# A change to a kernel

A Trainium2 kernel in raw Bass. Each change is traced through the code before it is run; then its result is given, and at the end why.

## The inputs

From the reference program:

~~~python
D_MODEL = 1024
BATCH = 1
SEQ = 256
DEPTH = 1
GRID_W = 64
CTX_LEN = 256
N_MIXERS = 2
M_HEADS = 4
M_DV = D_MODEL // M_HEADS
M_DK = M_DV // 2
M_CHUNK = 128
M_PROJ = 2 * M_HEADS * M_DK + 2 * M_HEADS * M_DV + 4 * M_HEADS
F_GROUPS = 8
F_GROUP_DIM = D_MODEL // F_GROUPS
FFN_DIM = 2816
CONV_W = 3
EPS = 1e-6
PLE_DIM = 256
MIX_WIDTH = D_MODEL
GDN_WIDTH = D_MODEL // 2
GDN_HEAD_DIM = 128
GDN_HEADS = GDN_WIDTH // GDN_HEAD_DIM
FOX_WIDTH = MIX_WIDTH - GDN_WIDTH
FOX_HEAD_DIM = 64
FOX_HEADS = FOX_WIDTH // FOX_HEAD_DIM
CONV_WIDTH = 4
CHUNK = 64
Q_BLOCK = 128
D_FF = -(-8 * D_MODEL // (3 * 256)) * 256
IN_SIZES = [3 * GDN_WIDTH, GDN_WIDTH, GDN_HEADS, GDN_HEADS, 3 * FOX_WIDTH, FOX_HEADS]
D_IN = sum(IN_SIZES)
IN_SPLITS = [sum(IN_SIZES[:i + 1]) for i in range(len(IN_SIZES) - 1)]
_drawn_inputs = setup_inputs
def setup_inputs(seed=0):
    out = dict(first_inputs(seed))
    for name, value in second_inputs(seed + 1).items():
        if name != "x":
            out[name + "_2"] = value
    return out
def setup_inputs(seed=0):
    import zlib
    import numpy as np
    out = dict(_drawn_inputs(seed))
    spreads = {}
    factors = {'ffn_conv_b': 6.832, 'ple_norm_w_2': 4.374}
    for name, (base, spread) in spreads.items():
        noise = np.random.default_rng([zlib.crc32(name.encode()), seed]).standard_normal(out[name].shape)
        drawn = base * np.exp(spread * noise) if base else spread * noise
        out[name] = __import__('jax').numpy.asarray(drawn.astype(out[name].dtype))
    for name, factor in factors.items():
        out[name] = (out[name] * factor).astype(out[name].dtype)
    return out
~~~

## The kernel

This version passes the check below. Parts that the changes do not touch are left out, as marked.

~~~python
from contextlib import ExitStack
import concourse.bass as bass
from concourse import mybir
F32 = mybir.dt.float32
F32R = mybir.dt.float32r
ALU = mybir.AluOpType
ACT = mybir.ActivationFunctionType
AX_X = mybir.AxisListType.X
P = 128
T = 256
TT = T // P
D = 1024
KD = D // P
NB = 512
# ... lines 15 to 17 left out
MH, DK, DV = 4, 128, 256
FF = 2816
KF = FF // P
# ... lines 21 to 26 left out
FOX_ORDER = (0, 2, 1, 3)
FH, FD = 8, 64
# ... lines 29 to 34 stand in the diff
    groups, split, at = [], [], {}
    def add(w, k0, nk, c0, ncol, consumer="split"):
        if consumer == "split":
            split.append(len(groups))
        groups.append((w[k0 * P:(k0 + nk) * P, c0:c0 + ncol].rearrange("(k p) n -> p k n", p=P), nk, ncol, consumer))
    def block(name, w, c0, nk=KD, ada_after=()):
# ... lines 41 to 77 left out
        tiles("gdn", w_in, 2 * j * P)
# ... lines 79 to 91 left out
    for n in range(2):
        block("down2", I["w_down_2"][0], n * NB, KF)
    at["ple_p"] = [len(split)]
    add(I["w_ple_proj_2"][0], 0, 2, 0, D)
# ... lines 96 to 109 stand in the diff
            if name not in sems:
# ... lines 111 to 128 stand in the diff
            before = 0
            for stage, n in FAMILY[kind]:
                if stage == name:
                    return before
                before += n
        def sb(scope, name, shape, dt=F32):
            return scope.enter_context(nc.sbuf_tensor(name, shape, dt))
        ps = ctx.enter_context(nc.psum_tensor("ps", [P, 8, NB], F32))
# ... lines 137 to 141 left out
        yg = full[:].rearrange("p k t -> p (k t)").rearrange("p (t n) -> p t n", t=TT)
        h_hi = sb(ctx, "h_hi", [P, KD, T], F32R)
        h_lo = sb(ctx, "h_lo", [P, KD, T], F32R)
        ident = sb(ctx, "ident", [P, P])
# ... lines 146 to 150 left out
        diag = sb(ctx, "diag", [P, 2 * TT, P])
# ... lines 152 to 155 left out
        for name, src in VEC:
# ... lines 157 to 161 left out
        def pcol(name, k):
            return cols[:, bass.ds(col[name] + k, 1)]
# ... lines 164 to 167 left out
        mod2 = sb(ctx, "mod2", [P, 2 * KD])
        mhalf = sb(ctx, "mhalf", [P, 16])
        ss = sb(ctx, "ss", [P, 64])
        rstd = sb(ctx, "rstd", [P, 64])
        junk = sb(ctx, "junk", [P, D])
        tmp = sb(ctx, "tmp", [P, 2, NB])
        with ExitStack() as b1:
            gp1 = sb(b1, "gp1", [P, D])
            gp2 = sb(b1, "gp2", [P, D])
# ... lines 177 to 208 left out
                bias = sb(mx, "bias", [P, 2, NB])
# ... lines 210 to 226 left out
                act_lo = sb(fs, "act_lo", [P, KF, T], F32R)
# ... lines 228 to 282 left out
            pgate = sb(b3, "pgate", [P, TT, D])
        raw_in = [S(f"raw_in{i}") for i in range(RING)]
        hi_ready, lo_ready, group_used = S("hi_ready"), S("lo_ready"), S("group_used")
# ... lines 286 to 302 left out
        def chained(eng, name):
            count = [0]
            def link(ins):
                count[0] += 1
                ins.then_inc(S(name), 1)
                eng.wait_ge(S(name), count[0])
# ... lines 309 to 316 left out
        def _(sp):
# ... lines 318 to 329 left out
            def loads(name, w, halves):
                def step(r, u):
# ... lines 332 to 335 left out
                    for half, c0 in enumerate(starts):
                        s, later = in_round(at[name][2 * u + half], r)
                        sp.wait_ge(lo_ready, s - RING + 1 + 2 * ROUND * later)
                        sp.dma_start(raw_view(split[s]), w[:, bass.ds(c0, 2 * P)].rearrange("(k p) n -> p k n", p=P))\
                            .then_inc(raw_in[split[s] % RING], 16)
                rounds(sp, step)
            first, last = split[at["up"][0]], split[at["up"][-1]]
# ... lines 343 to 345 left out
            loads("up", I["ffn_up_w"][0], (FF, 0))
            for g in range(last + 1, first2):
                load(g)
            loads("gate_up", I["w_gate_up_2"][0], (0, FF))
# ... lines 350 to 362 stand in the diff
            link = chained(pool, "pool_chain")
            def rms_scale(name, c0, n, width, halves=False, apart=TT):
                s = ss[:, c0:c0 + n]
                if halves:
                    link(pool.tensor_tensor(s, s, ss[:, c0 + apart:c0 + apart + n], ALU.add))
                link(pool.tensor_scalar(s, s, 1.0 / width, EPS, ALU.mult, ALU.add))
                pool.tensor_tensor(rstd[:, c0:c0 + n], s, mhalf[:, 0:n], ALU.pow).then_inc(S("rstd"), 1)
# ... lines 370 to 374 left out
            keep(ident[:], ALU.not_equal, [[-1, P]], 1, fill=1.0).then_inc(S("const_ready"), 1)
# ... lines 376 to 419 left out
            weighted_keys(2)
            weighted_keys(3)
# ... lines 422 to 439 stand in the diff
                pool.tensor_tensor(full[:, pair, :], h_hi[:, pair, :].bitcast(F32), h_lo[:, pair, :].bitcast(F32), ALU.add)\
                    .then_inc(S("full_ready"), 1)
            pool.wait_ge(S("x_upd"), 8)
# ... lines 443 to 450 left out
            pool.tensor_tensor(level[:, 0, :], level[:, 0, :], ident[:], ALU.subtract).then_inc(S("level_ready"), 1)
            for i in range(4):
# ... lines 453 to 456 left out
                pool.tensor_tensor(rstd[:, c], s, mhalf[:, 0:GH], ALU.pow).then_inc(S("rstd_l2"), 1)
# ... lines 458 to 485 left out
                    level_of(i + 1)
# ... lines 487 to 497 stand in the diff
        @block.scalar
        def _(act):
            s_next = [0]
            def hi_until(n):
                while s_next[0] < min(n, n_split):
                    s = s_next[0]
                    raw_arrived(act, split[s])
                    if s >= RING:
                        act.wait_ge(group_used, s - RING + 1)
                    act.copy(part_view(w_hi, s), raw_view(split[s])).then_inc(hi_ready, 1)
                    s_next[0] += 1
            def hi_ahead(s0, r, u):
                s, r = in_round(s0 + 2 * u, r)
                raw_arrived(act, split[s], r)
                act.wait_ge(group_used, s - RING + 1 + 2 * ROUND * r)
                act.copy(part_view(w_hi, s), raw_view(split[s])).then_inc(hi_ready, 1)
            def load(dst, src, sem_name):
                act.dma_start(dst, src).then_inc(S(sem_name), 16)
            n_sums = [0]
            def sum_sq(src, c):
# ... lines 518 to 544 stand in the diff
            act.wait_ge(S("vec_T"), 1)
            act.activation(cpad[:, :, 0:2], ps[:, 7, 0:2 * KD].rearrange("p (c k) -> p k c", c=2), ACT.Silu)\
                .then_inc(S("c_ready"), 1)
            load(ctx_tok, I["ctx"][0].rearrange("(t p) n -> p t n", p=P), "ctx_in")
# ... lines 549 to 557 left out
            for i in range(4):
                act.wait_ge(S("tr"), i + 1)
# ... lines 560 to 602 left out
            for h in range(MH):
                act.wait_ge(S("qk_T"), h + 1)
                bank = ps[:, 5 + h % 2, :]
# ... lines 606 to 645 left out
            hi_until(14)
            gate_o(0)
            gate_o(1)
# ... lines 649 to 660 stand in the diff
                j = ROUND * r + u
                act.wait_ge(group_used, U0 + 2 * j + 1)
                act.wait_ge(S("act_full"), j + 1)
                for f in range(2):
                    k = 2 * j + f
                    act.activation(cv[:, u, f, :], ps[:, 2 * u, f * T:(f + 1) * T], ACT.Identity,
                                   bias=pcol("conv_b", k), scale=pcol("conv_w", KF + k)).then_inc(S("conv_mid"), 1)
# ... lines 668 to 671 left out
                act.wait_ge(S("act_full"), ROUND + j + 1)
# ... lines 673 to 682 stand in the diff
            load(wsm[:, :, 8:16], I["w_in_2"][0][:, f0:f0 + FH].rearrange("(k p) n -> p k n", p=P), "small_in")
# ... lines 684 to 690 stand in the diff
                s = at["gdn"][j]
                hi_until(s + 3)
                act.wait_ge(group_used, s + 1)
                for f in range(2):
                    act.activation(r5[:, 2 * j + f, :], ps[:, j % 2, f * T:(f + 1) * T], ACT.Copy,
                                   scale=pcol("conv2", 36 + 2 * j + f)).then_inc(S("conv2_mid"), 1)
# ... lines 697 to 703 left out
            act.activation(sp2[:], sp2[:], ACT.Exp, scale=-1.0).then_inc(S("gate_exp"), 1)
# ... lines 705 to 708 left out
            def fsum_out(i):
                act.wait_ge(S("fsum_mm"), i + 1)
                act.activation(neg_c[:, 2 * i:2 * i + 2, :], ps[:, 7, :].rearrange("p (b t) -> p b t", b=2), ACT.Copy,
                               scale=-1.0).then_inc(S("neg_c_out"), 1)
# ... lines 713 to 823 left out
            def mix_hi(i):
                act.wait_ge(S("tr"), base("tr", "mix") + i + 1)
                k = 2 * MIX_PAIRS[i]
                dst, src = h_hi[:, k:k + 2, :], ps[:, 2 + i, :].rearrange("p (f t) -> p f t", f=2)
                if i < 2:
                    act.copy(dst, src).then_inc(S("hi"), 1)
                else:
                    act.activation(dst, src, ACT.Copy, scale=pcol("gdn_norm", 0)).then_inc(S("hi"), 1)
# ... lines 832 to 837 left out
            for t in range(TT):
                act.wait_ge(S("o_mm"), t + 1)
                for h in range(GH):
# ... lines 841 to 853 stand in the diff
                j = ROUND * r + u
                act.wait_ge(group_used, V0 + 2 * j + 1)
                act.wait_ge(S("act_full"), base("act_full", "gate_up") + j + 1)
# ... lines 857 to 860 left out
                act.wait_ge(S("act_full"), base("act_full", "gate_up") + ROUND + j + 1)
                act.copy(act2_hi[:, bass.ds(2 * j, 2), :], actf2[:, u]).then_inc(S("act_hi_ready"), 1)
            rounds(act, gate_up_step)
            s_next[0] = V0 + 2 * PAIRS + 3
# ... lines 865 to 877 stand in the diff
                    i = TT * n + t
                    if t == 0:
                        act.wait_ge(S("ple_mm"), n + 1)
                    else:
                        act.wait_ge(group_used, at["ple_g"][n] + 2)
# ... lines 883 to 889 stand in the diff
            s_next, a_next = [0], [0]
            def ada2_group():
                i = a_next[0]
                v, n, half = i // 4, i // 2 % 2, i % 2
# ... lines 894 to 906 left out
            def lo_until(n):
                while s_next[0] < min(n, n_split):
                    s = s_next[0]
                    while a_next[0] < len(ada2) and ada2[a_next[0]] < split[s]:
                        ada2_group()
                    dve.wait_ge(hi_ready, s + 1)
                    dve.tensor_tensor(part_view(w_lo, s), raw_view(split[s]), part_view(w_hi, s).bitcast(F32),
                                      ALU.subtract).then_inc(lo_ready, 1)
                    s_next[0] += 1
            def lo_ahead(s0, r, u):
                s, r = in_round(s0 + 2 * u, r)
                dve.wait_ge(hi_ready, s + 1 + 2 * ROUND * r)
                dve.tensor_tensor(part_view(w_lo, s), raw_view(split[s]), part_view(w_hi, s).bitcast(F32),
# ... lines 920 to 953 stand in the diff
                    dve.wait_ge(group_used, at[name][n] + nk)
                    c = slice(n * NB, (n + 1) * NB)
                    for t in range(TT):
                        dve.tensor_tensor(x[:, t, c], x[:, t, c], ps[:, 4 + 2 * n + t, :], ALU.add).then_inc(S("x_upd"), 1)
# ... lines 958 to 960 left out
            def first_diagonals(c):
                dve.wait_ge(S("rstd"), c + 1)
                for t in (TT * c, TT * c + 1):
                    dve.tensor_scalar(diag[:, t, :], ident[:], rstd[:, t:t + 1], None, ALU.mult).then_inc(S("diag"), 1)
# ... lines 965 to 968 left out
            for i in range(4):
                dve.wait_ge(S("tr"), 4 + i + 1)
# ... lines 971 to 982 left out
            gain = cols[:, col["pre_mix"]:col["pre_mix"] + KD].unsqueeze(2).to_broadcast([P, KD, 2])
# ... lines 984 to 986 left out
            for i, (lo, src, pair) in enumerate(first_pairs(h_lo, c_lo)):
# ... lines 988 to 995 left out
                if i:
                    lo, src, hi, pair = pending[i - 1]
                    dve.wait_ge(S("hi"), i)
                    lo_part(lo[:, pair, :], src[:, pair, :], hi[:, pair, :], "hT")
            lo, src, hi, pair = pending[-1]
# ... lines 1001 to 1108 left out
            def gated_head(h):
                dve.wait_ge(S("so_ready"), 4)
                dve.wait_ge(S("rstd"), base("rstd", "head") + h + 1)
                for t in range(TT):
                    c = slice(h * DV, (h + 1) * DV)
                    r = SS["head"] + TT * h + t
                    dve.scalar_tensor_tensor(ymix[:, t, c], hsum[:, t, c], rstd[:, r:r + 1], so[:, t, c], ALU.mult, ALU.mult)\
                        .then_inc(S("y1_ready"), 1)
# ... lines 1117 to 1127 left out
            link(dve.tensor_tensor(mod2[:], ps[:, 2, 0:2 * KD], bias2, ALU.add))
            dve.scalar_tensor_tensor(mod2[:, KD:], mod2[:, KD:], 1.0, cols[:, col["pre_ffn"]:col["pre_ffn"] + KD],
                                     ALU.add, ALU.mult).then_inc(S("mods_out"), 1)
            head_out(2)
# ... lines 1132 to 1147 stand in the diff
            dve.sem_inc(S("act_full"), ROUND)
            lo_until(U0 + 3)
            def up_step(r, u):
# ... lines 1151 to 1163 left out
                dve.wait_ge(group_used, U0 + 2 * j + 2)
# ... lines 1165 to 1168 left out
                lo_part(act_lo[:, pair, :], actf[:, u], act_hi[:, pair, :], "act_lo")
            rounds(dve, up_step)
            s_next[0] = U0 + 2 * PAIRS + 3
# ... lines 1172 to 1184 stand in the diff
                dve.wait_ge(S("conv2_mid"), 2 * j + 2)
                for f in (2 * j, 2 * j + 1):
# ... lines 1187 to 1306 left out
            A0 = at["att_out"][0]
# ... lines 1308 to 1325 left out
            def mix_lo(i):
# ... lines 1327 to 1331 left out
                else:
                    dve.scalar_tensor_tensor(h_lo[:, pair, :], src, pcol("gdn_norm", 0), h_hi[:, pair, :].bitcast(F32),
                                             ALU.mult, ALU.subtract).then_inc(S("hT"), 1)
# ... lines 1335 to 1340 left out
            for t in range(TT):
                dve.wait_ge(S("ss"), base("ss", "gdn") + GH * (t + 1))
                link(dve.tensor_tensor(og[:, t, :], ps[:, (0, 6)[t], :], zs[:, t, :], ALU.mult))
                dve.wait_ge(S("rstd"), base("rstd", "gdn") + t + 1)
                c = SS["gdn"] + GH * t
                dve.tensor_tensor(heads(mix[:, t, 0:GH * GD]), heads(og[:, t, :]), per_head(rstd[:, c:c + GH]), ALU.mult)\
# ... lines 1347 to 1362 stand in the diff
            def gate_up_step(r, u):
                j = ROUND * r + u
                lo_ahead(V0 + 3, r, u)
                dve.wait_ge(S("silu_ready"), PAIRS + j + 1)
                dve.wait_ge(group_used, V0 + 2 * j + 2)
# ... lines 1368 to 1374 left out
            dve.wait_ge(S("p_T"), 1)
            dve.tensor_copy(pT[:].rearrange("p k t -> p (k t)"), ps[:, 6, :]).then_inc(S("pT_ready"), 1)
# ... lines 1377 to 1385 stand in the diff
                for t in range(TT):
                    i = TT * n + t
                    c = slice(n * NB, (n + 1) * NB)
                    dve.wait_ge(S("sig_ready"), i + 1)
                    link(dve.tensor_tensor(pgate[:, t, c], pgate[:, t, c], tmp[:, i % 2, :], ALU.mult))
                    dve.tensor_tensor(x[:, t, c], x[:, t, c], pgate[:, t, c], ALU.add).then_inc(S("x_upd"), 1)
            dve.wait_ge(S("last_in"), 32)
            for t in range(TT):
                dve.wait_ge(S("rstd"), base("rstd", "final") + t + 1)
                dve.scalar_tensor_tensor(pgate[:, t, :], x[:, t, :], rstd[:, SS["final"] + t:SS["final"] + t + 1], gp3[:], ALU.mult, ALU.mult)\
                    .then_inc(S("result"), 1)
        @block.tensor
        def _(pe):
# ... lines 1399 to 1407 left out
            def weights(s):
                pe.wait_ge(lo_ready, s + 1)
                return part_view(w_hi, s), part_view(w_lo, s)
            def token_group(s, g0, nk, source, ready=None):
                a_hi, a_lo, t, bank = source
                hi, lo = part_view(w_hi, s), part_view(w_lo, s)
                tok = slice(t * P, (t + 1) * P)
                k0 = 4 * (s - g0)
                for i, k in enumerate(range(k0, min(k0 + 4, nk))):
                    if ready is not None:
                        ready(k, t)
# ... lines 1419 to 1427 stand in the diff
                            free(i)
                        ins = token_group(s, g0, nk, source, ready)
                        if done is not None and s == last and i < len(sources) - 1:
                            ins.then_inc(S(done), 1)
# ... lines 1432 to 1462 stand in the diff
                n = src.shape[0]
                return pe.transpose(dst, src, ident[0:n, 0:n])
            X0, X1 = (h_hi, h_lo, 0), (h_hi, h_lo, 1)
# ... lines 1466 to 1469 left out
            flip(ps[:, 7, 0:2 * KD], c_rows[:]).then_inc(S("vec_T"), 1)
            def ada1_group(i):
                n, half = i // 2, i % 2
# ... lines 1473 to 1487 left out
            def first_transposed(c, i):
                if c:
                    pe.wait_ge(S("x_out"), i + 1)
                for k in (2 * i, 2 * i + 1):
                    for t in range(TT):
                        if i == 0 and k == 0:
                            pe.wait_ge(S("diag"), TT * c + t + 1)
                        dst = ps[:, 2 + i, k % 2 * T + t * P:k % 2 * T + (t + 1) * P]
# ... lines 1496 to 1623 left out
            def outputs(h):
# ... lines 1625 to 1628 left out
                for d in range(2):
                    pr = prob[:, h, d, :]
                    for t in range(TT):
                        dst = ps[:, 4 + 2 * d + t, 0:DV + 1]
# ... lines 1633 to 1649 left out
            token_block(at["o"][0], [(*X0, 0), (*X1, 1)], free=lambda i: pe.wait_ge(S("v_done"), 4 + i + 1),
                        after_first=lambda: scores(3))
            out_states(0)
            mark("o1")
            token_block(at["o"][1], [(*X0, 2), (*X1, 3)], free=lambda i: pe.wait_ge(S("v_done"), 6 + i + 1),
                        after_first=lambda: out_states(2))
# ... lines 1656 to 1667 left out
            outputs(3)
# ... lines 1669 to 1693 stand in the diff
                pe.wait_ge(ada2_used, len(ada2))
# ... lines 1695 to 1709 stand in the diff
                for t in range(TT):
# ... lines 1711 to 1713 left out
                ins.then_inc(S("sgate_mm"), 1)
# ... lines 1715 to 1721 stand in the diff
                    ins = flip(ps[:, bank, h * GD:(h + 1) * GD], r5[:, 4 * i + h, t * P:(t + 1) * P])
# ... lines 1723 to 1733 left out
            def forget_sums(i):
# ... lines 1735 to 1738 left out
                for b in range(2):
                    f0, f1 = (lf2[:, t, 2 * i + b:2 * i + b + 1].to_broadcast([P, P]) for t in range(TT))
                    c = b * T
                    pe.matmul(ps[:, 7, c:c + P], f0, s_le_t[:], start=True, stop=True)
# ... lines 1743 to 1749 stand in the diff
                elif m == 2:
                    pe.wait_ge(S("fox_v_out"), TT)
# ... lines 1752 to 1758 stand in the diff
            gdn_tiles(1)
# ... lines 1760 to 1801 left out
            def by_token(name, t):
                g0 = at[name][0]
# ... lines 1804 to 1914 left out
            def mix_pair(i):
# ... lines 1916 to 1925 left out
                ins.then_inc(S("tr"), 1)
            def att_out(i, t):
                half, n = i // 2, i % 2
                k0 = 2 * MIX_PAIRS[2 * half]
                hi, lo = weights(at["att_out"][0] + i)
                tok = slice(t * P, (t + 1) * P)
                for kk in range(GH):
                    if n == 0 and t == 0 and kk % 2 == 0:
                        pe.wait_ge(S("hT"), base("hT", "mix") + 2 * half + kk // 2 + 1)
                    ins = mm3(ps[:, OUT_BANKS[n][t], :], (h_hi[:, k0 + kk, tok], h_lo[:, k0 + kk, tok]),
# ... lines 1936 to 1941 stand in the diff
            pe.wait_ge(S("u_out"), 1)
            for h in range(GH):
                hs = slice(h * GD, (h + 1) * GD)
# ... lines 1945 to 1964 left out
            att_out(0, 1)
            att_out(1, 0)
# ... lines 1967 to 1980 stand in the diff
            for k in range(2):
                for t in range(TT):
                    ins = flip(ps[:, 6, k * T + t * P:k * T + (t + 1) * P], p_tok[:, t, k * P:(k + 1) * P])
# ... lines 1984 to 1989 left out
            hi, lo = weights(s)
            for n in range(2):
                for t in range(TT):
                    for k in range(2):
                        tok, c = slice(t * P, (t + 1) * P), slice(n * NB, (n + 1) * NB)
                        ins = mm3(ps[:, 2 * n + t, :], (p_hi[:, k, tok], p_lo[:, k, tok]), (hi[:, k, c], lo[:, k, c]),
# ... lines 1996 to 2002 stand in the diff
                token_block(at["ple_g"][n], [(*X0, 2 * n), (*X1, 2 * n + 1)], ready=hT("norm5") if n == 0 else None,
                            done="ple_mm")
# ... lines 2005 to 2023 left out
~~~

## The check

Each version is built for the chip and then run in the instruction-level simulator with its race detector on. The run must end, and the outputs must be finite and agree with the reference within bounds. A version can fail by a data race, a semaphore race, a deadlock, NaN or inf, wrong values, a read of memory that it has not written, or a refusal by the build. The simulator fills memory that was never written with NaN and refuses most reads of bytes that still belong to an earlier tile. The race detector takes semaphore waits and drains, with what follows from them, as order. Queue order serves between TensorE's matmuls and transposes, except in the row-tile case below; on another engine it does not order a compute instruction's write after an earlier compute instruction's read, whatever the distance. It also counts as data races, when nothing orders them, two engines on one PSUM bank and 32-partition quadrant, reads included; two matmuls from different row tiles of one tiling mode into one bank and quadrant; and two Pool instructions in which different Q7 cores both read or both write the same 16 partitions, the cores being counted from each operand's start partition. A wait on an engine's compute instruction covers its earlier compute instructions. Most reads of SBUF or PSUM bytes last written under another tensor's name are refused, padding included.

## Change 1, to the kernel above

~~~diff
--- before.py
+++ after.py
@@ -29,6 +29,7 @@
 PLE = 256
 LEVELS = (2, 4, 8, 16, 32, 64)
 FOX_STEPS = ((1, None), (2, None), (3, 4), (5, 6), (7, 8), (9, None))
+NORM_BANKS = {"norm2": (0, 1, 6, 7), "norm3": (0, 1, 2, 3), "norm4": (0, 4, 5, 6), "norm5": (4, 5, 6, 7)}
 MIX_PAIRS = (2, 3, 0, 1)
 NEG = -1.0e30
 def plan_groups(I):
@@ -96,14 +97,11 @@
     for n in range(2):
         block("ple_g", I["w_ple_gate_2"][0], n * NB)
     return groups, split, at
-def two_blocks(nc, I, out, STOP=None):
+def two_blocks(nc, I, out):
     groups, split, at = plan_groups(I)
     ada1 = [g for g, x in enumerate(groups) if x[3] == "ada1"]
     ada2 = [g for g, x in enumerate(groups) if x[3] == "ada2"]
     n_split = len(split)
-    last_group = {"A": split[at["o"][1] + 1], "B": split[at["mix_out"][1] + 1], "D": split[at["down"][1] + 5],
-                  "E": split[at["att_out"][0] + 3], None: len(groups) - 1}[STOP]
-    n_split = sum(1 for g in split if g <= last_group)
     with ExitStack() as ctx:
         sems = {}
         def S(name):
@@ -111,18 +109,19 @@
                 sems[name] = ctx.enter_context(nc.semaphore(name))
             return sems[name]
         FAMILY = {
-            "ss": (("norm1", 4), ("head", 8), ("post1", 4), ("norm2", 4), ("post2", 4), ("norm3", 4), ("gdn", 8),
-                   ("norm4", 4), ("norm5", 4), ("final", 4)),
-            "rstd": (("norm1", 2), ("head", 4), ("post1", 1), ("norm2", 1), ("post2", 1), ("norm3", 1), ("gdn", 2),
-                     ("norm4", 1), ("norm5", 1), ("final", 2)),
+            "ss": (("norm1", 4), ("head", 8), ("post1", 8), ("post2", 8), ("gdn", 8), ("norm4", 4), ("norm5", 4),
+                   ("final", 4)),
+            "rstd": (("norm1", 2), ("head", 4), ("post1", 4), ("post2", 4), ("gdn", 2), ("norm4", 2), ("norm5", 2),
+                     ("final", 2)),
+            "t0_done": (("mix_out", 1), ("down", 1), ("att_out", 1)),
             "diag": (("norm1", 4), ("norm2", 2), ("norm3", 2), ("norm4", 2), ("norm5", 2)),
         }
         FAMILY["act_full"] = (("up", ROUND + PAIRS), ("gate_up", ROUND + PAIRS))
         for kind in ("conv_mid", "conv_done", "silu_ready", "act_hi_ready", "act_lo"):
             FAMILY[kind] = (("up", PAIRS), ("gate_up", PAIRS))
-        for kind in ("tr", "hi", "hT"):
-            FAMILY[kind] = tuple((name, KD // 2 if name == "mix" else KD)
-                                 for name in ("norm1", "y1", "norm2", "norm3", "mix", "norm4", "norm5"))
+        for kind, n in (("tr", KD // 2), ("hi", KD), ("hT", KD)):
+            FAMILY[kind] = (("norm1", KD), ("y1", n), ("norm2", n), ("norm3", n), ("mix", KD // 2), ("norm4", n),
+                            ("norm5", n))
         SS = {"norm1": 0, "head": 4, "post1": 12, "norm2": 16, "post2": 20, "norm3": 24, "l2": 28, "gdn": 44,
               "norm4": 52, "norm5": 56, "final": 60}
         def base(kind, name):
@@ -350,13 +349,8 @@
             for g in range(last2 + 1, len(groups)):
                 load(g)
             for t in range(TT):
-                if STOP:
-                    if STOP != "A":
-                        sp.wait_ge(S("x_upd"), {"B": 4, "D": 8, "E": 12}[STOP])
-                    sp.dma_start(out[0, t * P:(t + 1) * P, :], x[:, t, :]).then_inc(S("out_done"), 16)
-                else:
-                    sp.wait_ge(S("result"), t + 1)
-                    sp.dma_start(out[0, t * P:(t + 1) * P, :], pgate[:, t, :]).then_inc(S("out_done"), 16)
+                sp.wait_ge(S("result"), t + 1)
+                sp.dma_start(out[0, t * P:(t + 1) * P, :], pgate[:, t, :]).then_inc(S("out_done"), 16)
             sp.wait_ge(S("out_done"), 16 * TT)
         @block.gpsimd
         def _(pool):
@@ -422,18 +416,14 @@
             for h in range(MH):
                 pool.wait_ge(S("ss"), base("ss", "head") + TT * (h + 1))
                 rms_scale("head", SS["head"] + TT * h, TT, DV)
-            pool.wait_ge(S("ss"), base("ss", "post1") + 4)
-            rms_scale("post1", SS["post1"], TT, D, halves=True)
-            if STOP == "B":
-                return
-            pool.wait_ge(S("ss"), base("ss", "norm2") + 4)
-            rms_scale("norm2", SS["norm2"], TT, D, halves=True)
-            pool.wait_ge(S("ss"), base("ss", "post2") + 4)
-            rms_scale("post2", SS["post2"], TT, D, halves=True)
-            if STOP == "D":
-                return
-            pool.wait_ge(S("ss"), base("ss", "norm3") + 4)
-            rms_scale("norm3", SS["norm3"], TT, D, halves=True)
+            def post_norm(post, norm):
+                for t in range(TT):
+                    pool.wait_ge(S("ss"), base("ss", post) + 3 * (t + 1))
+                    rms_scale(post, SS[post] + t, 1, D, halves=True)
+                    pool.wait_ge(S("ss"), base("ss", post) + 3 * (t + 1) + 2)
+                    rms_scale(norm, SS[norm] + t, 1, D, halves=True)
+            post_norm("post1", "norm2")
+            post_norm("post2", "norm3")
             for i in range(4):
                 pair = slice(2 * i, 2 * i + 2)
                 pool.wait_ge(S("hT"), base("hT", "norm3") + 2 * i + 2)
@@ -487,11 +477,10 @@
             for t in range(TT):
                 pool.wait_ge(S("ss"), base("ss", "gdn") + GH * (t + 1))
                 rms_scale("gdn", SS["gdn"] + GH * t, GH, GD)
-            if STOP == "E":
-                return
-            for name in ("norm4", "norm5"):
-                pool.wait_ge(S("ss"), base("ss", name) + 4)
-                rms_scale(name, SS[name], TT, D, halves=True)
+            for name, counts in (("norm4", (2, 4)), ("norm5", (3, 4))):
+                for t in range(TT):
+                    pool.wait_ge(S("ss"), base("ss", name) + counts[t])
+                    rms_scale(name, SS[name] + t, 1, D, halves=True)
             for t in range(TT):
                 pool.wait_ge(S("ss"), base("ss", "final") + TT + t + 1)
                 rms_scale("final", SS["final"] + t, 1, D, halves=True)
@@ -518,27 +507,33 @@
                 n_sums[0] += 1
                 act.activation(junk[:, 0:src.shape[-1]], src, ACT.Square, accum_out=ss[:, c:c + 1]).then_inc(S("ss"), 1)
                 act.wait_ge(S("ss"), n_sums[0])
-            def norm(name, updates, by_token):
-                for i in range(4):
-                    t, n = (i // 2, i % 2) if by_token else (i % 2, i // 2)
-                    act.wait_ge(S("x_upd"), updates + i + 1)
-                    sum_sq(x[:, t, n * NB:(n + 1) * NB], SS[name] + TT * n + t)
-            def post(name, product):
+            def norm_half(name, updates, i, t, n):
+                act.wait_ge(S("x_upd"), updates + i + 1)
+                sum_sq(x[:, t, n * NB:(n + 1) * NB], SS[name] + TT * n + t)
+            def post_norm(post, norm, product, bank0, updates):
                 for n in range(2):
                     done = at[product][n] + at[product][1] - at[product][0]
-                    hi_until(done + 2)
-                    act.wait_ge(group_used, done)
+                    hi_until(done + 2 - n)
                     for t in range(TT):
-                        sum_sq(ps[:, 4 + 2 * n + t, :], SS[name] + TT * n + t)
-            def hi_T(name, bank0=0, scale=None, shift=None):
-                for k in range(KD):
-                    act.wait_ge(S("tr"), base("tr", name) + k + 1)
-                    src = ps[:, bank0 + k % 4, 0:T]
-                    if shift is None:
-                        ins = act.activation(h_hi[:, k, :], src, ACT.Copy, scale=scale(k))
-                    else:
-                        ins = act.activation(h_hi[:, k, :], src, ACT.Identity, scale=scale(k), bias=shift(k))
-                    ins.then_inc(S("hi"), 1)
+                        if n == 1 and t == 0:
+                            act.wait_ge(S("t0_done"), base("t0_done", product) + 1)
+                        else:
+                            act.wait_ge(group_used, done)
+                        sum_sq(ps[:, bank0 + 2 * n + t, :], SS[post] + TT * n + t)
+                        if n == 1:
+                            for half in range(2):
+                                norm_half(norm, updates, 2 * t + half, t, half)
+                hi_until(done + 2)
+            def hi_T(name, banks, scale, shift=None, pairs=range(KD // 2)):
+                for i in pairs:
+                    act.wait_ge(S("tr"), base("tr", name) + i + 1)
+                    for k in (2 * i, 2 * i + 1):
+                        src = ps[:, banks[i], k % 2 * T:(k % 2 + 1) * T]
+                        if shift is None:
+                            ins = act.activation(h_hi[:, k, :], src, ACT.Copy, scale=scale(k))
+                        else:
+                            ins = act.activation(h_hi[:, k, :], src, ACT.Identity, scale=scale(k), bias=shift(k))
+                        ins.then_inc(S("hi"), 1)
             load(c_rows[KD:, :], I["c_ctx"].rearrange("(k p) -> k p", p=P), "c_in")
             load(x[:], I["x"][0].rearrange("(t p) n -> p t n", p=P), "x_in")
             act.wait_ge(S("const_ready"), 1)
@@ -649,12 +644,9 @@
             hi_until(15)
             for h in range(MH):
                 head_squares(h)
-            hi_T("y1", scale=lambda k: pcol("m_norm", k))
-            post("post1", "mix_out")
-            if STOP == "B":
-                return
-            norm("norm2", 0, True)
-            hi_T("norm2", scale=lambda k: mod2[:, KD + k:KD + k + 1], shift=lambda k: mod2[:, k:k + 1])
+            hi_T("y1", (0, 1, 0, 1), lambda k: pcol("m_norm", k))
+            post_norm("post1", "norm2", "mix_out", 2, 0)
+            hi_T("norm2", NORM_BANKS["norm2"], scale=lambda k: mod2[:, KD + k:KD + k + 1], shift=lambda k: mod2[:, k:k + 1])
             U0 = at["up"][0]
             hi_until(U0 + 3)
             def up_step(r, u):
@@ -673,10 +665,7 @@
                 act.copy(act_hi[:, bass.ds(2 * j, 2), :], actf[:, u]).then_inc(S("act_hi_ready"), 1)
             rounds(act, up_step)
             s_next[0] = U0 + 2 * PAIRS + 3
-            post("post2", "down")
-            if STOP == "D":
-                return
-            norm("norm3", 4, True)
+            post_norm("post2", "norm3", "down", 4, 4)
             load(wsm[:, :, 0:8], I["w_in_2"][0][:, 4 * GH * GD:4 * GH * GD + 2 * GH].rearrange("(k p) n -> p k n", p=P),
                  "small_in")
             f0 = 4 * GH * GD + 2 * GH + 3 * FH * FD
@@ -684,7 +673,7 @@
             load(gprm[:, 0:4], I["dt_bias_2"][0].partition_broadcast(P), "small_in")
             load(gprm[:, 4:8], I["a_log_2"][0].partition_broadcast(P), "small_in")
             load(gprm[:, 8:16], I["fox_f_bias_2"][0].partition_broadcast(P), "small_in")
-            hi_T("norm3", scale=lambda k: pcol("attn_norm", k))
+            hi_T("norm3", NORM_BANKS["norm3"], lambda k: pcol("attn_norm", k))
             G0 = at["gdn"][0]
             hi_until(G0 + 3)
             def gdn_mid(j):
@@ -841,13 +830,13 @@
                     sum_sq(ps[:, (0, 6)[t], h * GD:(h + 1) * GD], SS["gdn"] + GH * t + h)
             mix_hi(2)
             mix_hi(3)
+            hi_until(at["att_out"][0] + 5)
+            for i in range(4):
+                norm_half("norm4", 8, i, i // 2, i % 2)
             hi_until(at["att_out"][0] + 6)
-            if STOP == "E":
-                return
-            norm("norm4", 8, False)
             load(p_tok[:], I["p_2"][0, 0].rearrange("(t p) n -> p t n", p=P), "last_in")
             load(gp3[:], I["final_norm_w_2"].partition_broadcast(P), "last_in")
-            hi_T("norm4", scale=lambda k: pcol("ffn_norm", k))
+            hi_T("norm4", NORM_BANKS["norm4"], lambda k: pcol("ffn_norm", k))
             V0 = at["gate_up"][0]
             hi_until(V0 + 3)
             def gate_up_step(r, u):
@@ -865,13 +854,14 @@
             act.wait_ge(S("pT_ready"), 1)
             act.copy(p_hi[:], pT[:]).then_inc(S("p_hi"), 1)
             hi_until(at["down2"][1] + 6 + 2)
-            norm("norm5", 12, False)
+            for i in range(4):
+                norm_half("norm5", 12, i, i % 2, i // 2)
             hi_until(at["ple_p"][0] + 3)
             act.wait_ge(group_used, at["ple_p"][0] + 1)
             for n in range(2):
                 for t in range(TT):
                     bank_out(pgate[:, t, n * NB:(n + 1) * NB], 2 * n + t, "p_out")
-            hi_T("norm5", 4, scale=lambda k: pcol("ple_norm", k))
+            hi_T("norm5", NORM_BANKS["norm5"], lambda k: pcol("ple_norm", k))
             for n in range(2):
                 hi_until(at["ple_g"][n] + 4)
                 for t in range(TT):
@@ -883,7 +873,8 @@
                     if i >= 2:
                         act.wait_ge(S("x_upd"), 16 + i - 1)
                     bank_out(tmp[:, i % 2, :], i, "sig_ready", ACT.Sigmoid)
-            norm("final", 16, False)
+            for i in range(4):
+                norm_half("final", 16, i, i % 2, i // 2)
         @block.vector
         def _(dve):
             link = chained(dve, "dve_chain")
@@ -920,34 +911,36 @@
                                   ALU.subtract).then_inc(lo_ready, 1)
             def lo_part(lo, src, hi, want):
                 dve.tensor_tensor(lo, src, hi.bitcast(F32), ALU.subtract).then_inc(S(want), 1)
-            def transposed(name, scale, shift=None, bank0=0):
+            def transposed(name, banks, scale, shift=None):
                 for k in range(KD):
-                    dve.wait_ge(S("hi"), base("hi", name) + k + 1)
-                    src, hi = ps[:, bank0 + k % 4, 0:T], h_hi[:, k, :].bitcast(F32)
+                    dve.wait_ge(S("hi"), base("hi", name) + k // 2 * 2 + 2)
+                    src, hi = ps[:, banks[k // 2], k % 2 * T:(k % 2 + 1) * T], h_hi[:, k, :].bitcast(F32)
                     if shift:
                         link(dve.tensor_scalar(full[:, k, :], src, scale(k), shift(k), ALU.mult, ALU.add))
                         ins = dve.tensor_tensor(h_lo[:, k, :], full[:, k, :], hi, ALU.subtract)
                     else:
                         ins = dve.scalar_tensor_tensor(h_lo[:, k, :], src, scale(k), hi, ALU.mult, ALU.subtract)
                     ins.then_inc(S("hT"), 1)
-            def diagonal(name):
-                dve.wait_ge(S("rstd"), base("rstd", name) + 1)
-                for t in range(TT):
-                    c = SS[name] + t
-                    dve.tensor_scalar(diag[:, t, :], ident[:], rstd[:, c:c + 1], None, ALU.mult).then_inc(S("diag"), 1)
-            def post_residual(name, gain):
-                for n in range(2):
-                    for t in range(TT):
-                        dve.wait_ge(S("ss"), base("ss", name) + TT * n + t + 1)
-                        c = slice(n * NB, (n + 1) * NB)
-                        link(dve.tensor_tensor(yg[:, t, c], ps[:, 4 + 2 * n + t, :], gain[:, c], ALU.mult))
-                dve.wait_ge(S("rstd"), base("rstd", name) + 1)
-                for t in range(TT):
+            def diagonal(name, t, count):
+                dve.wait_ge(S("rstd"), count)
+                c = SS[name] + t
+                dve.tensor_scalar(diag[:, t, :], ident[:], rstd[:, c:c + 1], None, ALU.mult).then_inc(S("diag"), 1)
+            def post_norm(post, norm, gain, bank0):
+                def gained(n, t, count):
+                    dve.wait_ge(S("ss"), base("ss", post) + count)
+                    c = slice(n * NB, (n + 1) * NB)
+                    link(dve.tensor_tensor(yg[:, t, c], ps[:, bank0 + 2 * n + t, :], gain[:, c], ALU.mult))
+                gained(0, 0, 1)
+                gained(0, 1, 2)
+                for t in range(TT):
+                    gained(1, t, 3 * (t + 1))
+                    dve.wait_ge(S("rstd"), base("rstd", post) + 2 * t + 1)
                     for n in range(2):
                         c = slice(n * NB, (n + 1) * NB)
-                        r = SS[name] + t
+                        r = SS[post] + t
                         dve.scalar_tensor_tensor(x[:, t, c], yg[:, t, c], rstd[:, r:r + 1], x[:, t, c], ALU.mult, ALU.add)\
                             .then_inc(S("x_upd"), 1)
+                    diagonal(norm, t, base("rstd", post) + 2 * t + 2)
             def residual(name, nk):
                 for n in range(2):
                     lo_until(at[name][n] + nk + 2)
@@ -1132,16 +1125,13 @@
             lo_until(15)
             gated_head(0)
             gated_head(1)
+            gated_head(2)
             head_out(3)
-            gated_head(2)
             gated_head(3)
-            transposed("y1", lambda k: pcol("m_norm", k))
-            lo_until(at["mix_out"][1] + 4)
-            post_residual("post1", gp1)
-            if STOP == "B":
-                return
-            diagonal("norm2")
-            transposed("norm2", lambda k: mod2[:, KD + k:KD + k + 1], lambda k: mod2[:, k:k + 1])
+            transposed("y1", (0, 1, 0, 1), lambda k: pcol("m_norm", k))
+            lo_until(at["mix_out"][1] + 3)
+            post_norm("post1", "norm2", gp1, 2)
+            transposed("norm2", NORM_BANKS["norm2"], lambda k: mod2[:, KD + k:KD + k + 1], lambda k: mod2[:, k:k + 1])
             def up_half(u):
                 return ps[:, 2 * u + 1, :].rearrange("p (f t) -> p f t", f=2)
             U0 = at["up"][0]
@@ -1172,13 +1162,9 @@
             lo_until(at["down"][1] + 2)
             dve.wait_ge(S("ada_sum"), 3)
             times_gate(0, gp2)
-            lo_until(at["down"][1] + 6)
-            post_residual("post2", gp2)
-            if STOP == "D":
-                return
             lo_until(at["down"][1] + 6 + 1)
-            diagonal("norm3")
-            transposed("norm3", lambda k: pcol("attn_norm", k))
+            post_norm("post2", "norm3", gp2, 4)
+            transposed("norm3", NORM_BANKS["norm3"], lambda k: pcol("attn_norm", k))
             G0 = at["gdn"][0]
             def gdn(j):
                 lo_until(at["gdn"][j] + 3)
@@ -1347,16 +1333,18 @@
                     .then_inc(S("mix_ready"), 1)
             mix_lo(2)
             mix_lo(3)
-            for n in range(2):
-                lo_until(A0 + 5 + n)
-                dve.wait_ge(group_used, A0 + 3 + n)
-                c = slice(n * NB, (n + 1) * NB)
-                for t in range(TT):
+            lo_until(A0 + 5)
+            for t in range(TT):
+                if t == 0:
+                    dve.wait_ge(S("t0_done"), base("t0_done", "att_out") + 1)
+                else:
+                    dve.wait_ge(group_used, A0 + 4)
+                for n in range(2):
+                    c = slice(n * NB, (n + 1) * NB)
                     dve.tensor_tensor(x[:, t, c], x[:, t, c], ps[:, OUT_BANKS[n][t], :], ALU.add).then_inc(S("x_upd"), 1)
-            if STOP == "E":
-                return
-            diagonal("norm4")
-            transposed("norm4", lambda k: pcol("ffn_norm", k))
+            for t in range(TT):
+                diagonal("norm4", t, base("rstd", "norm4") + t + 1)
+            transposed("norm4", NORM_BANKS["norm4"], lambda k: pcol("ffn_norm", k))
             V0 = at["gate_up"][0]
             dve.sem_inc(S("act_full"), ROUND)
             lo_until(V0 + 3)
@@ -1377,9 +1365,9 @@
             dve.wait_ge(S("p_hi"), 1)
             lo_part(p_lo[:], pT[:], p_hi[:], "p_lo")
             residual("down2", 6)
-            lo_until(at["ple_p"][0] + 3)
-            diagonal("norm5")
-            transposed("norm5", lambda k: pcol("ple_norm", k), bank0=4)
+            for t in range(TT):
+                diagonal("norm5", t, base("rstd", "norm5") + t + 1)
+            transposed("norm5", NORM_BANKS["norm5"], lambda k: pcol("ple_norm", k))
             lo_until(n_split)
             dve.wait_ge(S("p_out"), 4)
             for n in range(2):
@@ -1419,9 +1407,10 @@
                     ins = mm3(ps[:, bank, :], (a_hi[:, k, tok], a_lo[:, k, tok]), (hi[:, i, :], lo[:, i, :]),
                               k == 0, k == nk - 1)
                 return ins
-            def token_block(g0, sources, nk=KD, after_first=None, ready=None, free=None, done=None):
+            def token_block(g0, sources, nk=KD, after_first=None, ready=None, free=None, done=None, tail=None):
                 last = g0 + (nk + 3) // 4 - 1
-                for s in range(g0, last + 1):
+                together = range(g0, last - 1 if tail else last + 1)
+                for s in together:
                     weights(s)
                     for i, source in enumerate(sources):
                         if free is not None and s == g0:
@@ -1432,31 +1421,37 @@
                     ins.then_inc(group_used, 1)
                     if after_first is not None and s == g0:
                         after_first()
-            def feature_tiles(s, bank, r=0):
+                if tail:
+                    for i, source in enumerate(sources):
+                        for s in (last - 1, last):
+                            weights(s)
+                            ins = token_group(s, g0, nk, source, ready)
+                            if i == len(sources) - 1:
+                                ins.then_inc(group_used, 1)
+                            elif s == last:
+                                ins.then_inc(S("t0_done"), 1)
+            def feature_tiles(s, bank, r=0, ready=None):
                 s, r = in_round(s, r)
                 pe.wait_ge(lo_ready, s + 1 + 2 * ROUND * r)
                 hi, lo = part_view(w_hi, s), part_view(w_lo, s)
                 for f in range(2):
                     fs_ = slice(f * P, (f + 1) * P)
                     for k in range(KD):
+                        if ready is not None and f == 0:
+                            ready(k)
                         ins = mm3(ps[:, bank, f * T:(f + 1) * T], (hi[:, k, fs_], lo[:, k, fs_]),
                                   (h_hi[:, k, :], h_lo[:, k, :]), k == 0, k == KD - 1)
                 ins.then_inc(group_used, 1)
-            def transposed(name, src, by_diag, bank0=0, ready=None):
-                for k in range(KD):
-                    if k >= 4:
-                        pe.wait_ge(S("hT"), base("hT", name) + k - 3)
-                    if ready is not None:
-                        ready(k)
-                    for t in range(TT):
-                        if by_diag and k == 0:
-                            pe.wait_ge(S("diag"), base("diag", name) + t + 1)
-                        dst = ps[:, bank0 + k % 4, t * P:(t + 1) * P]
-                        if by_diag:
-                            ins = pe.matmul(dst, src[:, t, k * P:(k + 1) * P], diag[:, t, :], start=True, stop=True)
-                        else:
-                            ins = pe.transpose(dst, src[:, t, k * P:(k + 1) * P], ident[:])
-                    ins.then_inc(S("tr"), 1)
+            def transposed(name):
+                for t in range(TT):
+                    pe.wait_ge(S("diag"), base("diag", name) + t + 1)
+                    for k in range(KD):
+                        dst = ps[:, NORM_BANKS[name][k // 2], k % 2 * T + t * P:k % 2 * T + (t + 1) * P]
+                        ins = pe.matmul(dst, x[:, t, k * P:(k + 1) * P], diag[:, t, :], start=True, stop=True)
+                        if t == TT - 1 and k % 2:
+                            ins.then_inc(S("tr"), 1)
+            def pair_of(name):
+                return lambda k: pe.wait_ge(S("hT"), base("hT", name) + max(k + 1, 2))
             def hT(name):
                 return lambda k, t: pe.wait_ge(S("hT"), base("hT", name) + k + 1) if t == 0 else None
             def flip(dst, src):
@@ -1669,25 +1664,33 @@
             mark("gv+out23")
             pe.wait_ge(S("o_done"), 4)
             pe.wait_ge(S("mods_out"), 3)
-            transposed("y1", ymix, False, ready=lambda k: pe.wait_ge(S("y1_ready"), TT * (k // 2 + 1)))
+            def y_pair(h):
+                pe.wait_ge(S("y1_ready"), TT * (h + 1))
+                if h >= 2:
+                    pe.wait_ge(S("hT"), base("hT", "y1") + 2 * (h - 1))
+                for f in range(2):
+                    for t in range(TT):
+                        k = 2 * h + f
+                        ins = flip(ps[:, h % 2, f * T + t * P:f * T + (t + 1) * P], ymix[:, t, k * P:(k + 1) * P])
+                ins.then_inc(S("tr"), 1)
+            for h in range(MH - 1):
+                y_pair(h)
+            token_block(at["mix_out"][0], [(*X0, 2), (*X1, 3)], ready=hT("y1"), after_first=lambda: y_pair(MH - 1))
             mark("mix_out")
             pe.wait_ge(S("h_sum"), 2 * MH)
-            for n in range(2):
-                token_block(at["mix_out"][n], [(*X0, 4 + 2 * n), (*X1, 5 + 2 * n)], ready=hT("y1") if n == 0 else None)
-            if STOP == "B":
-                return
+            token_block(at["mix_out"][1], [(*X0, 4), (*X1, 5)], tail="t0_done")
             def ffn(name, norm):
-                pe.wait_ge(S("hT"), base("hT", norm) + KD)
                 def step(r, u):
                     pe.wait_ge(S("act_full"), base("act_full", name) + ROUND * r + u + 1)
                     for half in range(2):
-                        feature_tiles(at[name][2 * u + half], 2 * u + half, r)
+                        feature_tiles(at[name][2 * u + half], 2 * u + half, r, pair_of(norm) if u == half == 0 else None)
                 rounds(pe, step)
             def second(name, first, hi, lo, before_last=None):
                 pe.wait_ge(S("act_full"), base("act_full", first) + PAIRS + ROUND - 2)
                 for n in range(2):
                     token_block(at[name][n], [(hi, lo, 0, 4 + 2 * n), (hi, lo, 1, 5 + 2 * n)], nk=KF,
-                                ready=lambda k, t: pe.wait_ge(S("act_lo"), base("act_lo", first) + k // 2 + 1) if not n and not t else None)
+                                ready=lambda k, t: pe.wait_ge(S("act_lo"), base("act_lo", first) + k // 2 + 1) if not n and not t else None,
+                                tail="t0_done" if n and name == "down" else None)
                     if n == 0 and before_last is not None:
                         before_last()
             def gate2():
@@ -1695,15 +1698,13 @@
                 pe.wait_ge(S("act_full"), ROUND + PAIRS)
                 gate_vector(3, 0)
             mark("norm2")
-            transposed("norm2", x, True)
+            transposed("norm2")
             mark("up")
             ffn("up", "norm2")
             mark("down")
             second("down", "up", act_hi, act_lo, gate2)
-            if STOP == "D":
-                return
             mark("norm3")
-            transposed("norm3", x, True)
+            transposed("norm3")
             def small_gates():
                 pe.wait_ge(S("full_ready"), 4)
                 pe.wait_ge(S("small_in"), 16 * 7)
@@ -1715,7 +1716,7 @@
             def gdn_tiles(j):
                 if j >= 2:
                     pe.wait_ge(S("conv2_done"), 2 * (j - 1))
-                feature_tiles(at["gdn"][j], j % 2)
+                feature_tiles(at["gdn"][j], j % 2, ready=pair_of("norm3") if j == 0 else None)
             def to_tokens(i, t, bank):
                 pe.wait_ge(S("conv2_silu"), 4 * i + 4)
                 for h in range(GH):
@@ -1743,7 +1744,6 @@
                     pe.matmul(ps[:, 7, c + P:c + T], f0, ones[:], start=True, stop=False)
                     ins = pe.matmul(ps[:, 7, c + P:c + T], f1, s_le_t[:], start=False, stop=True)
                 ins.then_inc(S("fsum_mm"), 1)
-            pe.wait_ge(S("hT"), base("hT", "norm3") + 4)
             def fox_tiles(m):
                 if m < 2:
                     pe.wait_ge(S("conv2_done"), 8 + 2 * (m + 1))
@@ -1752,7 +1752,6 @@
                 else:
                     pe.wait_ge(S("fox_T"), 2 * m)
                 feature_tiles(at["fox"][m], m if m < 2 else 3)
-            pe.wait_ge(S("hT"), base("hT", "norm3") + KD)
             mark("gdn")
             gdn_tiles(0)
             small_gates()
@@ -1936,6 +1935,8 @@
                               (hi[:, kk, :], lo[:, kk, :]), half == 0 and kk == 0, half == 1 and kk == GH - 1)
                 if t == TT - 1:
                     ins.then_inc(group_used, 1)
+                elif i == 3:
+                    ins.then_inc(S("t0_done"), 1)
             mix_pair(0)
             mix_pair(1)
             pe.wait_ge(S("k_dec_ready"), 1)
@@ -1967,14 +1968,11 @@
             mix_pair(2)
             mix_pair(3)
             att_out(1, 1)
-            for i in (2, 3):
-                for t in range(TT):
-                    att_out(i, t)
-            if STOP == "E":
-                return
-            pe.wait_ge(S("x_upd"), 12)
+            for t in range(TT):
+                att_out(2, t)
+                att_out(3, t)
             mark("norm4")
-            transposed("norm4", x, True)
+            transposed("norm4")
             mark("gate_up")
             ffn("gate_up", "norm4")
             pe.wait_ge(S("last_in"), 32)
@@ -1996,7 +1994,7 @@
                                   k == 0, k == 1)
             ins.then_inc(group_used, 1)
             pe.wait_ge(S("x_upd"), 16)
-            transposed("norm5", x, True, bank0=4)
+            transposed("norm5")
             mark("norm5")
             pe.wait_ge(S("p_out"), 4)
             for n in range(2):
~~~

### Trace

1. The diff, hunk by hunk.
- `NORM_BANKS` gives each norm four banks, two features per bank. `STOP` goes.
- `FAMILY`: "ss" post1/post2 become 8 and absorb norm2/norm3. "rstd" post1/post2 become 4, norm4/norm5 become 2. "t0_done" is new. "tr" counts pairs (4) except norm1.
- SP: only the `result` branch stays.
- Pool: `post_norm` works per token tile; norm4/norm5 wait on (2,4) and (3,4).
- ACT: `norm_half`, `post_norm`, paired `hi_T`; y1 in banks 0,1, post1 in 2-5, post2 in 4-7; `hi_until` limits shift.
- DVE: paired `transposed`, per-tile `diagonal`, `post_norm`; `gated_head(2)` moves ahead of `head_out(3)`; att_out residual runs t-outer; lo limits shift.
- PE: `tail`, `ready` in `feature_tiles`, `transposed` without hT waits, `y_pair`, mix_out[0] in banks 2,3, att_out reordered, several hT/x_upd waits removed.

2. Do the ss and rstd counts agree? ACT `post_norm` emits: n=0 gives counts 1, 2; n=1,t=0 gives 3 and then norm halves 4, 5; t=1 gives 6, 7, 8. Pool waits `3*(t+1)` = 3, 6 and `3*(t+1)+2` = 5, 8. DVE `gained` waits 1, 2, 3, 6, and rstd `2*t+1` = 1, 3 and `2*t+2` = 2, 4. Pool's rstd order is post t0, norm t0, post t1, norm t1. Columns: ACT writes `SS+TT*n+t`; `rms_scale(..., SS+t, 1, halves=True)` adds column +TT. They agree. Norm4 sums go (t0,n0),(t0,n1),(t1,n0),(t1,n1), so (2,4) fits; norm5 goes n-outer, so t0 is complete at 3. ss total before norm4 is 4+8+8+8+8 = 36, matching the sums issued.

3. Is x_upd order consistent? DVE `post_norm` increments (t0,n0),(t0,n1),(t1,n0),(t1,n1); ACT waits `updates + 2*t+half+1`. att_out is now t-outer and ACT uses `i // 2, i % 2`. residual("down2") stays n-outer with `i % 2, i // 2`. Consistent.

4. Can post_norm deadlock? For t=0: ACT sum 3 lets pool give rstd 1, DVE updates x twice, ACT sums 4 and 5, pool gives rstd 2, DVE writes the diag. Then ACT sum 6 needs only `group_used`. No cycle.

5. Does `tail` hold weights too long? mix_out[1] has nk=8, so last = g0+1 and `together` is empty; source 0 uses both groups, then source 1 uses both and increments `group_used`. With M = at["mix_out"][0], ACT stops at `hi_until(done + 2 - n)` = M+5 for n=1, so its last index is M+4, needing `group_used >= M+5-RING`. RING's line is left out; for 3, the smallest depth the other limits suggest, this is M+2, reached after mix_out[0]. DVE `lo_until(at["mix_out"][1] + 3)` is also M+5, and that hi follows two sums without a DVE dependency. For down (nk=22, base E) four groups go together and two form the tail: index E+12 needs E+10 at RING 3, exactly the groups finished before the tail. The later `hi_until(done + 2)` comes after `group_used` reached done. No hang.

6. Are mix_out[0]'s banks 2,3 free, since the `h_sum` wait now comes after it? The old y1 transposes wrote banks 0-3 at this place after `o_done` 4, `mods_out` 3 and y1_ready. Those waits still precede, and y1_ready is now at least 6. Banks 4,5 are written after `h_sum`. The mix_out[0] weights, M and M+1, are within `hi_until(15)`/`lo_until(15)`: q, k, v, o take 2+2+4+4 = 12 groups, so M = 12.

7. y_pair bank reuse: h=2 in bank 0 waits hT 2, h=3 in bank 1 waits hT 4. DVE increments hT for a feature after waiting `k // 2 * 2 + 2` on hi, so ACT has left the bank too, and ACT and DVE never share a bank. y_pair(3) runs after group M, which needs features 0-3 only; M+1 waits hT up to 8. mix_out[1] has no `ready`, but PE has already waited for all eight.

8. Does moving `gated_head(2)` starve anything? It needs rstd of head 2, from head_squares(2), which rests on head_out(2), earlier in DVE's stream. head_squares(3) comes after it on ACT. y1_ready order stays 0..3. Closed.

9. Norm transposes lose reuse waits. Four distinct banks hold all eight features, and `tr` fires only at t=1, odd k, when the bank is complete. Norm2's t=0 part writes 0,1,6,7 while post1's readers may still use 5: disjoint. Banks 6,7 had their readers closed by `h_sum`. Norm3 uses 0-3 against post2's 4-7. In the mix_out[1] tail ACT reads bank 4 after t0_done while PE writes 5; in down it reads 6 while PE writes 7. Each matmul is `start=True, stop=True`; the Trainium skill says `first_mm` clears bits and not data, so the t=0 columns survive.

10. Does the next stage overwrite norm data? Up's first tile writes bank 0 after `max(k + 1, 2)` = hT 2, so pair 0 has been read; its k loop reaches hT 8 before bank 1 is touched. gdn tile 0 does the same for norm3. For norm4, gate_up bank 0 holds pair 0 again. Norm5 uses 4-7, while ple_g writes 0-3 after `p_out` 4. The removed full waits are covered.

11. yg aliases `full`. Norm2's `transposed` writes `full` after DVE reads of yg, and DVE queue order does not serve. `diagonal(norm, 1, ...)` waits for rstd that follows ss 8, which follows x_upd 4 from those reads. The chain closes it.

12. att_out: order (2,0),(3,0),(2,1),(3,1); t0_done comes from i == 3, t=0, third in the family, and DVE waits 2+1. `OUT_BANKS` is left out. DVE reads only t=0's banks while PE writes t=1's; two of these live accumulations, each filling a whole bank, could not share one in any case. Norm4's PE start waits diag, which DVE writes after all four updates, replacing `x_upd` 12. Its banks 0,4,5,6 had their printed readers (og, mix_lo) earlier on DVE.

13. Removed `lo_until(ple_p + 3)`: residual("down2") reaches ple_p+2, enough for ple_p and ple_g's first group; the rest follows in `lo_until(n_split)` after norm5, whose transposes need no weights.

14. Forecast: no fault found. The riskiest access is mix_out[0] into banks 2,3 ahead of `h_sum`; `o_done`, `mods_out` and y1_ready close it. Left-out lines (RING, OUT_BANKS, head_out) leave some doubt. The version should pass.

Verdict before the run: it passes the check (chance of passing: 83 in 100).

### Result

The version passed the check.

## Why change 1 passed

A near version failed with a data race:

~~~text
PsumBankConflict: PSUM bank conflict (core 0): DVE READ(ps) and the earlier Activation READ(ps) both use PSUM bank 0, partitions 0-31, and nothing orders them: the earlier instruction is Activation instruction #101 and engine DVE is only synchronized with Activation instructions through #100.
Prior Instruction I-956 : ACT Activation out=[dt.float32r@h_hi_set+256:[[2048, 128], [1, 256]]] in=[dt.float32@ps_set+256:[[4096, 128], [1, 256]], 0, dt.float32@cols_set+89:[[233, 128], [1, 1]], 0] func=ActivationFunctionType.Copy  update:S[hi]++1
[cut]
~~~

From that version to this one:

~~~diff
--- before.py
+++ after.py
@@ -914,5 +914,5 @@
             def transposed(name, banks, scale, shift=None):
                 for k in range(KD):
-                    dve.wait_ge(S("hi"), base("hi", name) + k + 1)
+                    dve.wait_ge(S("hi"), base("hi", name) + k // 2 * 2 + 2)
                     src, hi = ps[:, banks[k // 2], k % 2 * T:(k % 2 + 1) * T], h_hi[:, k, :].bitcast(F32)
                     if shift:
~~~

The easiest place to break was the new packing of two features into one PSUM bank. In `hi_T`, ACT reads `ps[:, banks[i], k % 2 * T:(k % 2 + 1) * T]` for both k of a pair and increments `hi` after each. DVE's `transposed` then reads the same bank again. The line that keeps it right is `dve.wait_ge(S("hi"), base("hi", name) + k // 2 * 2 + 2)`: for k = 0 and k = 1 it waits for 2, so ACT has left the bank before DVE enters. ACT's next pair lies in another bank, and a bank is refilled for y1 only after `base("hT", "y1") + 2 * (h - 1)`.

The near version waited for `k + 1`. At k = 0 that is satisfied by the first feature's increment, while ACT may still be reading the second. The message shows this: I-956, Activation #101, reads `ps_set+256` and writes `h_hi_set+256`, which is feature 1 in bank 0, and DVE is synchronized only through #100. The DVE instruction is cut; likely it is the k = 0 read.

The deciding rule is stated by the check and the message: two engines on one bank and quadrant, reads included. The Trainium skill's PSUM page says read against read also collides on silicon; neither version's chip behaviour is shown (not run).

The trace in hindsight. Step 7 decided the case: it named the wait `k // 2 * 2 + 2` and concluded that ACT has left the bank, which is what the near run shows to be needed. The last step named a different access as the riskiest, mix_out[0] into banks 2,3, and that one raised no fault.

Step 5 guessed RING as 3. Step 6 worked out M = 12 although the lines that plan those groups are left out. Step 9 rested on left-out lines for the readers of banks 6 and 7, and step 12 on `OUT_BANKS`; step 12 also listed only DVE's readers, although ACT's `sum_sq` reads banks 0 and 6 as well. The pass settles in the simulator that none of these hangs or races, but it does not reveal RING's value.

To carry over. When a change packs two separately signalled tiles into one PSUM bank and quadrant, check that a second engine reading the first tile waits until the first engine has finished with every tile there, or that the first engine's later accesses there wait for that read, because reads of disjoint columns still conflict when nothing orders them.
